# A change to a kernel

A Trainium2 kernel in Tile. Each change is traced through the code before it is run; then its result is given, and at the end why.

## The inputs

From the reference program:

~~~python
D_MODEL = 1024
BATCH = 1
SEQ = 1024
DEPTH = 1
D_CONV = D_MODEL
CONV_A_WIDTH = 3
EXPAND = 2
D_INNER = EXPAND * D_MODEL
HEAD_DIM = 64
N_HEADS = D_INNER // HEAD_DIM
N_GROUPS = 4
D_STATE = 128
SSD_CONV_WIDTH = 4
CHUNK = 128
D_XBC = D_INNER + 2 * N_GROUPS * D_STATE
D_FF = 2816
FFN_CONV_WIDTH = 3
N_IN = 2 * D_MODEL + 3 * D_CONV + D_INNER + D_XBC + N_HEADS
EPS = 1e-5
DT_MIN = 1e-3
DT_MAX = 1e-1
kernel_name = "hybrid_shortconv_ssd_gated_merge_convffn"
_drawn_inputs = setup_inputs
def setup_inputs(seed: int = 0) -> dict:
    key = jax.random.key(seed)
    ks = jax.random.split(key, 24)
    f32 = jnp.float32
    def nrm(k, shape, scale):
        return jax.random.normal(k, shape, f32) * scale
    dt0 = jnp.exp(jax.random.uniform(ks[9], (DEPTH, N_HEADS), f32)
                  * (np.log(DT_MAX) - np.log(DT_MIN)) + np.log(DT_MIN))
    dt_bias = dt0 + jnp.log(-jnp.expm1(-dt0))
    return {
        "x": nrm(ks[0], (BATCH, SEQ, D_MODEL), 1.0),
        "norm_mix_w": 1.0 + nrm(ks[1], (DEPTH, D_MODEL), 0.02),
        "w_in": nrm(ks[2], (DEPTH, D_MODEL, N_IN), D_MODEL ** -0.5),
        "conv_a_w": nrm(ks[3], (DEPTH, CONV_A_WIDTH, D_CONV), CONV_A_WIDTH ** -0.5),
        "w_a_out": nrm(ks[4], (DEPTH, D_CONV, D_MODEL), D_CONV ** -0.5),
        "ssd_conv_w": nrm(ks[5], (DEPTH, SSD_CONV_WIDTH, D_XBC), SSD_CONV_WIDTH ** -0.5),
        "ssd_conv_b": nrm(ks[6], (DEPTH, D_XBC), 0.02),
        "dt_bias": dt_bias,
        "a_log": jnp.log(jax.random.uniform(ks[7], (DEPTH, N_HEADS), f32, 1.0, 16.0)),
        "d_skip": 1.0 + nrm(ks[8], (DEPTH, N_HEADS), 0.02),
        "ssd_norm_w": 1.0 + nrm(ks[10], (DEPTH, D_INNER), 0.02),
        "w_s_out": nrm(ks[11], (DEPTH, D_INNER, D_MODEL), D_INNER ** -0.5),
        "w_o": nrm(ks[12], (DEPTH, D_MODEL, D_MODEL), D_MODEL ** -0.5),
        "norm_ffn_w": 1.0 + nrm(ks[13], (DEPTH, D_MODEL), 0.02),
        "w_up": nrm(ks[14], (DEPTH, D_MODEL, 2 * D_FF), D_MODEL ** -0.5),
        "ffn_conv_w": nrm(ks[15], (DEPTH, FFN_CONV_WIDTH, D_FF), FFN_CONV_WIDTH ** -0.5),
        "ffn_conv_b": nrm(ks[16], (DEPTH, D_FF), 0.02),
        "w_down": nrm(ks[17], (DEPTH, D_FF, D_MODEL), D_FF ** -0.5),
        "final_norm_w": 1.0 + nrm(ks[18], (D_MODEL,), 0.02),
    }
def setup_inputs(seed=0):
    import zlib
    import numpy as np
    out = dict(_drawn_inputs(seed))
    spreads = {}
    factors = {'ssd_conv_b': 4.161,
     'd_skip': 8.0,
     'ssd_norm_w': 5.981,
     'norm_ffn_w': 4.302,
     'ffn_conv_b': 6.617,
     'final_norm_w': 2.902}
    for name, (base, spread) in spreads.items():
        noise = np.random.default_rng([zlib.crc32(name.encode()), seed]).standard_normal(out[name].shape)
        drawn = base * np.exp(spread * noise) if base else spread * noise
        out[name] = __import__('jax').numpy.asarray(drawn.astype(out[name].dtype))
    for name, factor in factors.items():
        out[name] = (out[name] * factor).astype(out[name].dtype)
    return out
~~~

## The kernel

This version passes the check below. Parts that the changes do not touch are left out, as marked.

~~~python
from contextlib import ExitStack
import concourse.bass as bass
import concourse.tile as tile
from concourse import mybir
from concourse._compat import with_exitstack
from concourse.masks import make_identity
F32 = mybir.dt.float32
F32R = mybir.dt.float32r
AF = mybir.ActivationFunctionType
ALU = mybir.AluOpType
PSUM = bass.MemoryType.PSUM
DRAM = bass.MemoryType.DRAM
P = 128
SEQ = 1024
DM = 1024
HALF = 512
NK = DM // P
NG = 4
NH = 32
HG = NH // NG
HD = 64
DFF = 2816
NFF = DFF // P
NCH = SEQ // P
EPS = 1e-5
GA, GS, BA, CA, VA, ZZ, XB, BB, CB = 0, 8, 16, 24, 32, 40, 56, 72, 76
NIN = 80 * P
def f32(ap):
    return ap.bitcast(F32)
# ... lines 30 to 54 left out
):
    nc = tc.nc
    pe, dve, act, pool, sp = nc.tensor, nc.vector, nc.scalar, nc.gpsimd, nc.sync
    def mkpool(name, bufs, **kw):
        return ctx.enter_context(tc.tile_pool(name=name, bufs=bufs, **kw))
    cst = mkpool("cst", 1)
    wp = mkpool("wp", 1)
    big = mkpool("big", 1)
    scr = mkpool("scr", 1)
    dram = mkpool("dram", 1, space=DRAM)
    psm = mkpool("psm", 4, space=PSUM)
    def big_tile(name, dt=F32, shape=(P, 4, HALF)):
        return big.tile(list(shape), dt, tag="big", name=name, bufs=NBIG)
    def s4(name):
        return scr.tile([P, SEQ + 4], F32, tag="s4", name=name, bufs=2)
    def b4(name, shape=(P, SEQ)):
        return scr.tile(list(shape), F32, tag="b4", name=name, bufs=NB4)
    def c2(name, dt=F32):
        return scr.tile([P, HALF], dt, tag="c2", name=name, bufs=NC2)
    def t2(name):
        return scr.tile([P, HALF], F32, tag="t2", name=name, bufs=NT2)
    def w2(name, tag="w", dt=F32R):
        return wp.tile([P, HALF], dt, tag=tag, name=name, bufs=NW if tag == "w" else NWX)
    def row(name, w=2 * P):
        return scr.tile([P, w], F32, tag="row", name=name, bufs=NROW)
    def tiny(name, w=1):
        return scr.tile([P, w], F32, tag="tiny", name=name, bufs=12)
    def mm_tile(name):
        return psm.tile([P, HALF], F32, tag="mm", name=name)
    def sd_tile(name):
        return psm.tile([P, HALF], F32, tag="sd", name=name)
    def const(shape, name, src=None):
        t = cst.tile(shape, F32, name=name)
        if src is not None:
            sp.dma_start(t, src)
        return t
    def split(v, hi, lo, eng=None):
        act.copy(hi, v)
        (eng or pool).tensor_tensor(lo, v, f32(hi), op=ALU.subtract)
    def wsplit(v, name, eng=None, tag="w"):
        hi, lo = w2(f"h_{name}", tag), w2(f"l_{name}", tag)
        split(v, hi, lo, eng)
        return hi, lo
    def load(src, name):
        raw = wp.tile([P, 1024], F32, tag="raw", name=f"raw_{name}", bufs=NRAW)
        sp.dma_start(raw, src)
        return raw
    ident = const([P, P], "ident")
    make_identity(nc, ident)
    nhalf = const([P, 1], "nhalf")
    dve.memset(nhalf, -0.5)
    def rms_rows(src, wb, name, dst, junk=None):
        ss = tiny(f"ss_{name}")
        act.activation(dst if junk is None else junk, src, AF.Square, accum_out=ss)
        rs = tiny(f"rs_{name}")
        dve.tensor_scalar(rs, ss, 1.0 / DM, EPS, op0=ALU.mult, op1=ALU.add)
        r = tiny(f"r_{name}")
        pool.tensor_tensor(r, rs, nhalf, op=ALU.pow)
        dve.scalar_tensor_tensor(dst, src, r, wb, op0=ALU.mult, op1=ALU.mult)
    def transposed(v, name, f=sd_tile):
        pts = []
        for q in range(2):
            pt = (sd_tile, f)[q](f"pt{q}_{name}")
            for k in range(4):
                kk = 4 * q + k
                pe.transpose(pt[:, k * P : (k + 1) * P], v[:, kk * P : (kk + 1) * P], ident)
            pts.append(pt.rearrange("p (k t) -> p k t", k=4))
        return pts
    COMBOS = ("a11", "a12", "a22", "s1", "s2", "s3", "s4")
    def operand(name, first=True):
        names = COMBOS[:2] if first else COMBOS[2:]
        return {
            c: (big_tile(f"{name}{c}h", F32R), big_tile(f"{name}{c}l", F32R)) for c in names
        }
    def fill_first(A, v, t, name):
        ts = slice(t * P, (t + 1) * P)
        for pt, c in zip(transposed(v, name), ("a11", "a12")):
            split(pt, A[c][0][:, :, ts], A[c][1][:, :, ts], dve)
    def fill_second(A, vts, name):
        pts, sls, sm = [], [], []
        for v, t in vts:
            pts.append(transposed(v, f"{name}{t}", mm_tile))
            sls.append(slice(t * P, (t + 1) * P))
        def piece(nm, i, f):
            return f(f"{nm}_{name}{vts[i][1]}").rearrange("p (k t) -> p k t", k=4)
        def wx(nm):
            return w2(nm, "wx", F32)
        def put(c, i, val, eng=dve):
            split(val, A[c][0][:, :, sls[i]], A[c][1][:, :, sls[i]], eng)
        def whole(c, i, f):
            o = piece(c, i, f)
            hi, lo = (f32(t[:, :, sls[i]]) for t in A[c])
            pool.tensor_tensor(o, hi, lo, op=ALU.add)
            return o
# ... lines 149 to 164 left out
        for i in both:
            put("s3", i, s3[i], pool)
            dve.tensor_tensor(a12[i], a12[i], s1[i], op=ALU.subtract)
            put("s4", i, a12[i], pool)
    def product(ps, c, w, start=True, stop=True):
        hi, lo = (t.rearrange("p (k c) -> p k c", k=4) for t in w)
        n = 0
        for wt, ct in ((hi, c[0]), (hi, c[1]), (lo, c[0])):
            for k in range(4):
                pe.matmul(
                    ps, wt[:, k, :], ct[:, k, :],
                    start=(start and n == 0), stop=(stop and n == 11),
                )
                n += 1
    class Pair:
        def __init__(self, A, src1, src2, name):
            self.A, self.src2, self.name = A, src2, name
            self.r1 = load(src1, f"1{name}")
        def prod(self, c, v, nm, f=mm_tile):
            name = self.name
            ps = f(f"p{nm}{name}")
            eng = dve if nm in LO_DVE else pool
            tag = "wx" if nm in ("t4", "b22") else "w"
            product(ps, self.A[c], wsplit(v, f"{nm}{name}", eng, tag))
            return ps
        def first(self, d1):
            self.d1 = d1
            p = self.prod("a11", self.r1[:, :HALF], "b11")
            self.m1 = c2(f"m1{self.name}")
            act.copy(self.m1, p)
            p = self.prod("a12", self.r1[:, HALF:], "b21")
            dve.tensor_tensor(d1[:, :HALF], self.m1, p, op=ALU.add)
            name, b11 = self.name, self.r1[:, :HALF]
            self.r2 = load(self.src2, f"2{name}")
            self.t1, self.t2 = t2(f"t1{name}"), t2(f"t2{name}")
            pool.tensor_tensor(self.t1, self.r2[:, :HALF], b11, op=ALU.subtract)
            pool.tensor_tensor(self.t2, self.r2[:, HALF:], self.t1, op=ALU.subtract)
        def second(self, d2):
            name, m1, d1 = self.name, self.m1, self.d1
            b21, t1, tb = self.r1[:, HALF:], self.t1, self.t2
            b12, b22 = self.r2[:, :HALF], self.r2[:, HALF:]
            p5 = self.prod("s1", t1, "t1", sd_tile)
            p = self.prod("s2", tb, "t2")
            u2 = c2(f"u2{name}")
            dve.tensor_tensor(u2, m1, p, op=ALU.add)
            t3 = t2(f"t3{name}")
            pool.tensor_tensor(t3, b22, b12, op=ALU.subtract)
            p = self.prod("s3", t3, "t3")
            u3 = c2(f"u3{name}")
            dve.tensor_tensor(u3, u2, p, op=ALU.add)
            dve.tensor_tensor(u2, u2, p5, op=ALU.add)
            dve.tensor_tensor(d2[:, HALF:], u3, p5, op=ALU.add)
            pool.tensor_tensor(tb, tb, b21, op=ALU.subtract)
            p = self.prod("a22", tb, "t4", sd_tile)
            dve.tensor_tensor(d1[:, HALF:], u3, p, op=ALU.subtract)
            p = self.prod("s4", b22, "b22", sd_tile)
            dve.tensor_tensor(d2[:, :HALF], u2, p, op=ALU.add)
    def pair(A, src1, src2, name, d1, d2):
        p = Pair(A, src1, src2, name)
        p.first(d1)
        p.second(d2)
    xd_ = [dram.tile([P, 10, SEQ], F32, name=f"ssd_in{g}") for g in range(NG)]
    tad = dram.tile([P, NK, SEQ], F32, name="tad")
    gad = dram.tile([P, NK, SEQ], F32, name="gad")
    gsd = dram.tile([P, NK, SEQ], F32, name="gsd")
    mad = dram.tile([P, NK, SEQ], F32, name="mad")
    acd = dram.tile([P, 2 * P], F32, name="acd")
    ead = dram.tile([P, 2 * P], F32, name="ead")
    ced = dram.tile([P, 2], F32, name="ced")
    hd = dram.tile([NCH, P, DM], F32, name="hd")
    gd = dram.tile([NFF, P, SEQ], F32, name="gd")
    QT = 2 * P
    zeros = const([P, 4], "zeros")
    dve.memset(zeros, 0.0)
    nw = scr.tile([P, DM], F32, tag="nw", name="nw_mix")
    xs = []
    for t in range(0, NCH, 2):
        xt = big_tile(f"x{t}", shape=(P, 2, DM))
        for i in range(2):
            sp.dma_start(xt[:, i, :], x[(t + i) * P : (t + i + 1) * P, :])
            xs.append(xt[:, i, :])
            if t + i == 0:
                sp.dma_start(nw, norm_mix_w.unsqueeze(0).to_broadcast([P, DM]))
    U = operand("u")
    def u_norm(t):
        rms_rows(xs[t], nw, f"x{t}", xs[t], s4(f"sq{t}")[:, :DM])
    for t in range(4):
        u_norm(t)
        fill_first(U, xs[t], t, f"u{t}")
    dt_ps = sd_tile("ps_dt")[:, :QT]
    dt_n = 0
    def dt_weights(v, nm):
        res = []
        for k in range(0, 4, 2):
            hi, lo = (
                w2(f"wdt{nm}{k}{s}")[:, : 2 * 224].rearrange("p (k c) -> p k c", k=2)
                for s in "hl"
            )
            for t in (hi, lo):
                dve.tensor_copy(
                    t, zeros[:, :2].unsqueeze(2).to_broadcast([P, 2, 224])
                )
            split(v[:, k : k + 2, :], hi[:, :, 96:128], lo[:, :, 96:128], dve)
            res.append((hi, lo))
        return res
    def dt_add(w, c, qs):
        nonlocal dt_n
        for q in qs:
            ts = slice((q % 2) * QT, (q % 2 + 1) * QT)
            for wi, ci in ((0, 0), (0, 1), (1, 0)):
                for k in range(4):
                    pe.matmul(
                        dt_ps, w[k // 2][wi][:, k % 2, 96 - 32 * q : 224 - 32 * q],
                        U[c][ci][:, k, ts], start=(dt_n == 0), stop=(dt_n == 95),
                    )
                    dt_n += 1
# ... lines 281 to 300 left out
    tri = const([P, P], "tri")
# ... lines 302 to 317 left out
    dsk = const([P, NH // 2], "dsk", d_skip)
    wns = const([P, NH // 2], "wns", ssd_norm_w)
    ones = const([P, P], "ones")
    dve.memset(ones, 1.0)
    tk = const([P, 3, 2, 4, NH], "tk")
    cdb = const([P, 4, NH, 2], "cdb")
    def decays(ps):
        zt = row("zt")
        dve.tensor_scalar(zt, ps, dtb, None, op0=ALU.add)
        ee = row("ee")
        act.activation(ee, zt, AF.Abs)
        act.activation(ee, ee, AF.Exp, scale=-1.0)
        s1 = row("s1")
        dve.tensor_scalar(s1, ee, 2.0, None, op0=ALU.add)
        dve.reciprocal(s1, s1)
        dve.tensor_tensor(s1, ee, s1, op=ALU.mult)
        s2 = ee
        dve.tensor_tensor(s2, s1, s1, op=ALU.mult)
        pp = row("pp")
        dve.tensor_scalar(pp, s2, 1.0 / 15, None, op0=ALU.mult)
        for k in (13, 11, 9, 7, 5, 3):
            dve.scalar_tensor_tensor(pp, pp, 1.0 / k, s2, op0=ALU.add, op1=ALU.mult)
        dve.scalar_tensor_tensor(pp, pp, 1.0, s1, op0=ALU.add, op1=ALU.mult)
        dve.tensor_scalar(zt, zt, 0.0, None, op0=ALU.max)
        dtv = s1
        dve.scalar_tensor_tensor(dtv, pp, 2.0, zt, op0=ALU.mult, op1=ALU.add)
        la = zt
        dve.tensor_scalar(la, dtv, nega, None, op0=ALU.mult)
        ac = s2
        for c in range(2):
            cs = slice(c * P, (c + 1) * P)
            dve.tensor_tensor_scan(
                ac[:, cs], ones, la[:, cs], 0.0, op0=ALU.mult, op1=ALU.add
            )
        sp.dma_start(acd, ac)
        ac3 = ac.rearrange("h (c l) -> h c l", c=2)
        ea = pp
        act.activation(ea, ac, AF.Exp)
        sp.dma_start(ead, ea)
        dd = la
        dve.tensor_tensor(
            dd.rearrange("h (c l) -> h c l", c=2),
            ac3[:, :, P - 1 : P].to_broadcast([P, 2, P]), ac3, op=ALU.subtract,
        )
        act.activation(dd, dd, AF.Exp)
        dve.tensor_tensor(dd, dd, dtv, op=ALU.mult)
        ce = tiny("ce", 2)
        act.activation(ce, ac3[:, :, P - 1], AF.Exp)
        sp.dma_start(ced, ce)
        sp.dma_start(
            cdb.rearrange("p q h c -> p (q h c)"),
            ced.rearrange("q c -> (q c)").unsqueeze(0).to_broadcast([P, 2 * P]),
        )
        tkf = tk.rearrange("p a c q h -> p (a c q h)")
        for b, arrs in enumerate(((ac, dtv), (dd,))):
            w = len(arrs) * QT
            pt = sd_tile(f"tkp{b}")[:, :w]
            for a, arr in enumerate(arrs):
                for c in range(2):
                    o = (2 * a + c) * P
                    pe.transpose(pt[:, o : o + P], arr[:, c * P : (c + 1) * P], ident)
            act.copy(tkf[:, b * HALF : b * HALF + w], pt)
    def ssd_slot(t):
        return (t // 4, t % 4) if t < 16 else ((t - 16) % 4, 4 + (t - 16) // 4)
    def conv4(ci, t):
        cv = b4(f"cv{t}")
# ... lines 384 to 393 left out
        g, slot = ssd_slot(t)
        sp.dma_start(xd_[g][:, slot, :], cv)
    def xbc_pair(t):
        cis = [s4(f"xbc{t + i}") for i in range(2)]
        for ci in cis:
            pool.memset(ci[:, 0:3], 0.0)
        d = [ci[:, 3 : 3 + SEQ] for ci in cis]
        pair(U, w_in[XB + t], w_in[XB + t + 1], f"xb{t}", *d)
        for i in range(2):
            conv4(cis[i], t + i)
    def z_pair(t):
        zs = [b4(f"z{t + i}") for i in range(2)]
        pair(U, w_in[ZZ + t], w_in[ZZ + t + 1], f"z{t}", *zs)
        for i, z in enumerate(zs):
            th = s4(f"zth{t + i}")[:, :SEQ]
            act.activation(th, z, AF.Tanh, scale=0.5)
            dve.scalar_tensor_tensor(z, th, 1.0, z, op0=ALU.add, op1=ALU.mult)
            sp.dma_start(xd_[(t + i) // 4][:, 6 + (t + i) % 4, :], z)
    def ca_pairs(i0):
        cvs = []
        for i in (i0, i0 + 1):
            cc = b4(f"cc{i}")
            pr = s4(f"pr{i}")
            pool.memset(pr[:, 0:2], 0.0)
            pv = pr[:, 2 : 2 + SEQ]
            pair(U, w_in[CA + i], w_in[VA + i], f"cv{i}", cc, pv)
            dve.tensor_tensor(pv, pv, cc, op=ALU.mult)
            dve.tensor_scalar(cc, pv, caw[:, i, 2:3], None, op0=ALU.mult)
            for j in range(2):
                dve.scalar_tensor_tensor(
                    cc, pr[:, j : j + SEQ], caw[:, i, j : j + 1], cc, op0=ALU.mult, op1=ALU.add
                )
            cvs.append(cc)
        bs = [s4(f"ba{i0 + i}")[:, :SEQ] for i in range(2)]
        pair(U, w_in[BA + i0], w_in[BA + i0 + 1], f"ba{i0}", *bs)
        for i in range(2):
            dve.tensor_tensor(cvs[i], cvs[i], bs[i], op=ALU.mult)
            sp.dma_start(tad[:, i0 + i, :], cvs[i])
    def gate_pair(b, dst, j):
        gt = [b4(f"gt{b + j + i}") for i in range(2)]
        pair(U, w_in[b + j], w_in[b + j + 1], f"g{b + j}", *gt)
        gates_done(gt, dst, j)
    def gates_done(gts, dst, j):
        for i, gt in enumerate(gts):
            act.activation(gt, gt, AF.Tanh, scale=0.5)
            sp.dma_start(dst[:, j + i, :], gt)
    for i, p in enumerate(head):
        d2 = b4(f"gt{2 * i + 1}")
        p.second(d2)
        gates_done((p.d1, d2), gad, 2 * i)
    decays(dt_ps)
    for t in range(0, 24, 2):
        xbc_pair(t)
        if t % 6 == 4:
            z_pair(t // 6 * 4)
            z_pair(t // 6 * 4 + 2)
    for i0 in range(0, NK, 2):
        ca_pairs(i0)
    for j in range(2 * NHEAD, NK, 2):
        gate_pair(GA, gad, j)
    for j in range(0, NK, 2):
        gate_pair(GS, gsd, j)
    def heads(t):
        return t.rearrange("p (h d) -> p h d", h=HG)
    def tiles(t):
        return t.rearrange("p (j l) -> p j l", j=4)
    states = {}
    def ssd_chunk(g, c, yh, yl):
        nm = f"{g}_{c}"
        q, cc = c // 2, c % 2
        hsl = slice(g * HG, (g + 1) * HG)
        cs = slice((c % 4) * P, (c % 4 + 1) * P)
        def per_head(a):
            return tk[:, a, cc, q, hsl].unsqueeze(2).to_broadcast([P, HG, HD])
        def over_tokens(t):
            return t[:, 4 * g : 4 * g + 4].unsqueeze(2).to_broadcast([P, 4, P])
        inp = b4(f"in{nm}", (P, 10, P))
        sp.dma_start(inp, xd_[g][:, :, c * P : (c + 1) * P])
        bt, ct = inp[:, 4, :], inp[:, 5, :]
        m = s4(f"m{nm}")[:, :SEQ].rearrange("p (h l) -> p h l", h=HG)
        h0, ls = q * NH + g * HG, slice(cc * P, (cc + 1) * P)
        sp.dma_start(m, acd[h0 : h0 + HG, ls].unsqueeze(0).to_broadcast([P, HG, P]))
        eb = t2(f"eb{nm}")
        if c > 0:
            for i in range(2):
                sp.dma_start(
                    tiles(eb)[i * HD : (i + 1) * HD],
                    ead[h0 + i : h0 + HG : 2, ls].unsqueeze(0).to_broadcast([HD, 4, P]),
                )
        px = sd_tile(f"px{nm}")
        for j in range(4):
            pe.transpose(px[:, j * P : (j + 1) * P], inp[:, j, :], ident)
        pb = sd_tile(f"pb{nm}")
        pe.transpose(pb[:, 0:P], bt, ident)
        pe.matmul(pb[:, P : 2 * P], bt, ct, start=True, stop=True)
        xd = c2(f"xd{nm}")
        dve.tensor_tensor(heads(xd), heads(px), per_head(1), op=ALU.mult)
        xe = c2(f"xe{nm}")
        act.copy(xe, px)
        pool.tensor_tensor(heads(xe), heads(xe), per_head(2), op=ALU.mult)
        xs = w2(f"xs{nm}", "wx", F32)
        for j in range(4):
            act.activation(
                tiles(xs)[:, j, :], inp[:, j, :], AF.Copy, scale=dsk[:, 4 * g + j : 4 * g + j + 1]
            )
        bk = row(f"bk{nm}", P)
        act.copy(bk, pb[:, 0:P])
        cb = row(f"cb{nm}", P)
        dve.tensor_tensor(cb, pb[:, P : 2 * P], tri, op=ALU.mult)
        for h in range(HG):
            act.activation(
                m[:, h, :], m[:, h, :], AF.Relu, scale=-1.0,
                bias=tk[:, 0, cc, q, g * HG + h : g * HG + h + 1],
            )
        act.activation(m, m, AF.Exp, scale=-1.0)
        dve.tensor_tensor(m, m, cb.unsqueeze(1).to_broadcast([P, HG, P]), op=ALU.mult)
        yield
        st = states.get(g)
        pd = sd_tile(f"pd{nm}")
        for h in range(HG):
            i, j = h % 2, h // 2
            pe.matmul(
                pd[i * HD : (i + 1) * HD, j * P : (j + 1) * P],
                xd[:, h * HD : (h + 1) * HD], m[:, h, :], start=True, stop=True,
            )
        y = eb
        if st is None:
            dve.tensor_tensor(y, pd, xs, op=ALU.add)
        else:
            po = sd_tile(f"po{nm}")
            for j in range(4):
                pe.matmul(
                    po[:, j * P : (j + 1) * P], st[:, j * P : (j + 1) * P], ct,
                    start=True, stop=True,
                )
            dve.tensor_tensor(y, po, eb, op=ALU.mult)
            pool.tensor_tensor(y, y, xs, op=ALU.add)
            dve.tensor_tensor(y, y, pd, op=ALU.add)
        if c < NCH - 1:
            pst = sd_tile(f"pst{nm}")
            pe.matmul(pst, bk, xe, start=True, stop=True)
            sn = c2(f"st{nm}")
            if st is None:
                act.copy(sn, pst)
            else:
                pool.tensor_tensor(
                    heads(sn), heads(st),
                    cdb[:, q, hsl, cc : cc + 1].to_broadcast([P, HG, HD]), op=ALU.mult,
                )
                dve.tensor_tensor(sn, sn, pst, op=ALU.add)
            states[g] = sn
        dve.tensor_tensor(tiles(y), tiles(y), inp[:, 6:10, :], op=ALU.mult)
        act.activation(xs, y, AF.Square)
        dve.tensor_tensor(xs[:, : 2 * P], xs[:, : 2 * P], xs[:, 2 * P :], op=ALU.add)
        dve.tensor_tensor(xs[:, :P], xs[:, :P], xs[:, P : 2 * P], op=ALU.add)
        yield
        pn = sd_tile(f"pn{nm}")
        pe.matmul(pn[:, :1], xs[:, :P], ones[:, :1], start=True, stop=True)
        r = tiny(f"yr{nm}")
        dve.tensor_scalar(r, pn[:, :1], 1.0 / HALF, 4.0 * EPS, op0=ALU.mult, op1=ALU.add)
        pool.tensor_tensor(r, r, nhalf, op=ALU.pow)
        diag = row(f"yd{nm}", P)
        act.activation(diag, ident, AF.Copy, scale=r)
        rb = pn[:, P : 2 * P]
        pe.matmul(rb, ones, diag, start=True, stop=True)
        for j in range(4):
            o = tiles(y)[:, j, :]
            dve.scalar_tensor_tensor(
                o, o, wns[:, 4 * g + j : 4 * g + j + 1], rb, op0=ALU.mult, op1=ALU.mult
            )
        split(tiles(y), yh[:, :, cs], yl[:, :, cs], dve)
        yield
    ta = {}
    def ta_half(hf):
        for q in range(2):
            hi = big_tile(f"tah{hf}{q}", F32R)
            lo = big_tile(f"tal{hf}{q}", F32R)
            for k in range(0, 4, 2):
                raw = load(
                    tad[:, 4 * q + k : 4 * q + k + 2, hf * HALF : (hf + 1) * HALF],
                    f"ta{hf}{q}{k}",
                ).rearrange("p (k t) -> p k t", k=2)
                split(raw, hi[:, k : k + 2, :], lo[:, k : k + 2, :])
            ta[hf, q] = (hi, lo)
    def y_a(j, hf):
        sl = slice(hf * HALF, (hf + 1) * HALF)
        raw = load(w_a_out[j], f"wa{j}{hf}")
        ps = mm_tile(f"ya{j}{hf}")
        for q in range(2):
            w = wsplit(raw[:, q * HALF : (q + 1) * HALF], f"wa{j}{q}{hf}")
            product(ps, ta[hf, q], w, start=q == 0, stop=q == 1)
        gh = t2(f"ga{j}{hf}")
        sp.dma_start(gh, gad[:, j, sl])
        dve.scalar_tensor_tensor(gh, gh, 1.0, ps, op0=ALU.add, op1=ALU.mult)
        sp.dma_start(mad[:, j, sl], gh)
    sacc = {}
    def s_out(g, hf, jp, y):
        raw = load(w_s_out[4 * g + jp], f"ws{g}{jp}{hf}")
        for jj in range(2):
            j = 2 * jp + jj
            ps = mm_tile(f"so{g}{j}{hf}")
            product(ps, y, wsplit(raw[:, jj * HALF : (jj + 1) * HALF], f"ws{g}{j}{hf}"))
            if g == 0 and j % 4 == 0:
                sacc[hf, j // 4] = big_tile(f"sacc{hf}{j // 4}")
            acc = sacc[hf, j // 4][:, j % 4, :]
            if g == 0:
                act.copy(acc, ps)
            else:
                dve.tensor_tensor(acc, acc, ps, op=ALU.add)
    def merge(hf):
        res = []
        for q in range(2):
            hi = big_tile(f"mh{hf}{q}", F32R)
            lo = big_tile(f"ml{hf}{q}", F32R)
            res.append((hi, lo))
        for j in range(0, NK, 2):
            q = j // 4
            hi, lo = res[q]
            sl = slice(hf * HALF, (hf + 1) * HALF)
            gs = b4(f"gs{hf}{j}", (P, 2, HALF))
            sp.dma_start(gs, gsd[:, j : j + 2, sl])
            ma = b4(f"ma{hf}{j}", (P, 2, HALF))
            sp.dma_start(ma, mad[:, j : j + 2, sl])
            for i in range(2):
                k = (j + i) % 4
                acc = sacc[hf, q][:, k, :]
                dve.scalar_tensor_tensor(
                    gs[:, i, :], gs[:, i, :], 1.0, acc, op0=ALU.add, op1=ALU.mult
                )
                dve.tensor_tensor(gs[:, i, :], gs[:, i, :], ma[:, i, :], op=ALU.add)
                split(gs[:, i, :], hi[:, k, :], lo[:, k, :])
        return res
    ta_half(0)
    live, done, y = [], [], None
    NS = NG * NCH
    def fill(n):
        if n < 4:
            y_a(2 * n, 0)
            y_a(2 * n + 1, 0)
            if n == 3:
                ta_half(1)
        elif n % 3 == 0 and n // 3 - 2 < NK:
            y_a(n // 3 - 2, 1)
        if n >= 6:
            g, hf, yy = done[(n - 6) // 4]
            s_out(g, hf, (n - 6) % 4, yy)
    def steps(n):
        nonlocal y
        if n < NS:
            g, c = divmod(n, NCH)
            if c % 4 == 0:
                y = (big_tile(f"yh{g}{c}", F32R), big_tile(f"yl{g}{c}", F32R))
                done.append((g, c // 4, y))
            live.append(ssd_chunk(g, c, *y))
        for ch in reversed(live):
            next(ch)
        if n >= 2 and live:
            live.pop(0)
        fill(n)
    for n in range(NS + 2):
        steps(n)
    hs = {}
    V = operand("v")
    nwf = scr.tile([P, DM], F32, tag="nw", name="nw_ffn")
    sp.dma_start(nwf, norm_ffn_w.unsqueeze(0).to_broadcast([P, DM]))
    def out_proj(mg, t0, nt):
        for n in range(2):
            ns = slice(n * HALF, (n + 1) * HALF)
            pss = [(sd_tile if n == 1 and nt == 4 else mm_tile)(f"wo{n}{t0 + t}") for t in range(nt)]
            for kp in range(4):
                raw = load(w_o[4 * n + kp], f"wo{n}{t0}{kp}")
                ws = [
                    wsplit(
                        raw[:, i * HALF : (i + 1) * HALF], f"wo{n}{t0}{kp}{i}",
                        dve if i == 1 else pool,
                    )
                    for i in range(2)
                ]
                for t in range(nt):
                    tt = (t0 + t) % 4
                    ts = slice(tt * P, (tt + 1) * P)
                    for i in range(2):
                        k = 2 * kp + i
                        mh, ml = (a[:, k % 4, ts] for a in mg[k // 4])
                        wh, wl = ws[i]
                        pe.matmul(pss[t], mh, wh, start=k == 0, stop=False)
                        pe.matmul(pss[t], mh, wl, start=False, stop=False)
                        pe.matmul(pss[t], ml, wh, start=False, stop=k == NK - 1)
            for t in range(nt):
                ht = hs[t0 + t][:, ns]
                dve.scalar_tensor_tensor(ht, pss[t], 0.5, ht, op0=ALU.mult, op1=ALU.add)
    def load_x(hf):
        for tp in range(2):
            t0 = 4 * hf + 2 * tp
            ht = big_tile(f"h{t0}", shape=(P, 2, DM))
            sp.dma_start(ht, x[t0 * P : (t0 + 2) * P, :].rearrange("(t p) c -> p t c", t=2))
            hs[t0], hs[t0 + 1] = ht[:, 0, :], ht[:, 1, :]
    def v_norm(t):
        sp.dma_start(hd[t], hs[t])
        v = b4(f"v{t}")
        rms_rows(hs[t], nwf, f"v{t}", v)
        return v
    mg = merge(0)
    load_x(0)
    out_proj(mg, 0, 4)
    for n in range(NS + 2, NS + 6):
        steps(n)
    mg = merge(1)
    load_x(1)
    for t in range(4):
        fill_first(V, v_norm(t), t, f"v{t}")
    V.update(operand("v", False))
    out_proj(mg, 4, 2)
    fill_second(V, [(v_norm(t), t - 4) for t in (4, 5)], "v")
    out_proj(mg, 6, 2)
    cis, ffn = {}, {}
    def ffn_first(i):
        cis[i] = ci = s4(f"fci{i}")
        pool.memset(ci[:, 0:2], 0.0)
        ffn[i] = Pair(V, w_up[i], w_up[NFF + i], f"up{i}")
        ffn[i].first(ci[:, 2 : 2 + SEQ])
    vs = [(v_norm(t), t - 4) for t in (6, 7)]
    ffn_first(0)
    fill_second(V, vs, "v")
    ffn_first(1)
    for i in range(NFF):
# ... lines 720 to 725 left out
        dve.tensor_scalar(
            cv, ci[:, 2 : 2 + SEQ], fcw[:, i, 2:3], fcb[:, i : i + 1], op0=ALU.mult, op1=ALU.add
        )
        for j in range(2):
            dve.scalar_tensor_tensor(
                cv, ci[:, j : j + SEQ], fcw[:, i, j : j + 1], cv, op0=ALU.mult, op1=ALU.add
            )
        th = ci[:, :SEQ]
        act.activation(th, cv, AF.Tanh)
        dve.scalar_tensor_tensor(cv, th, 1.0, cv, op0=ALU.add, op1=ALU.mult)
        dve.tensor_tensor(cv, cv, h3, op=ALU.mult)
        sp.dma_start(gd[i], cv)
    nwo = scr.tile([P, DM], F32, tag="nw", name="nw_out")
    sp.dma_start(nwo, final_norm_w.unsqueeze(0).to_broadcast([P, DM]))
    KF = NFF // 2
    halves = [slice(0, HALF), slice(HALF, SEQ)]
    def g_block(h, f):
        res = []
        for k0 in range(0, KF, 4):
            n = min(4, KF - k0)
            t = big_tile(f"g{h}{f}{k0}", shape=(P, n, HALF))
            for k in range(n):
                sp.dma_start(t[:, k, :], gd[f * KF + k0 + k][:, halves[h]])
                res.append(t[:, k, :])
        return res
    def b_load(dst, f, k, n=None):
        src = w_down[f * KF + k]
        sp.dma_start(dst, src if n is None else src[:, halves[n]])
    def raw_tile(name):
        return wp.tile([P, 1024], F32, tag="raw", name=f"raw_{name}", bufs=NRAW)
    def a_split(v, i, name, eng):
        if i == 0:
            hl = c2(f"gh{name}", F32R), c2(f"gl{name}", F32R)
        else:
            hl = w2(f"gh{name}", "wx"), w2(f"gl{name}", "wx")
        split(v, *hl, eng)
        return hl
    def sub(o, p, q, eng=dve):
        eng.tensor_tensor(o, p, q, op=ALU.subtract)
    def add(o, p, q, eng=dve):
        eng.tensor_tensor(o, p, q, op=ALU.add)
    def mms(ps, t, k, aa, bb):
        ts = slice(t * P, (t + 1) * P)
        pe.matmul(ps, aa[0][:, ts], bb[0], start=k == 0, stop=False)
        pe.matmul(ps, aa[0][:, ts], bb[1], start=False, stop=False)
        pe.matmul(ps, aa[1][:, ts], bb[0], start=False, stop=k == KF - 1)
    def sweep(name, prep, nprod, late, done, before=None, beside=None):
        banks = [
            [f(f"{name}{i}{t}") for i, f in zip(range(nprod), (mm_tile, sd_tile))]
            for t in range(4)
        ]
        held = []
        for k in range(KF):
            ops = prep(k)
            if k < KF - late:
                for t in range(4):
                    for i in range(nprod):
                        mms(banks[t][i], t, k, *ops[i])
            else:
                held.append((k, ops))
            if beside is not None:
                beside(k)
        if before is not None:
            before()
        for t in range(4):
            for k, ops in held:
                for i in range(nprod):
                    mms(banks[t][i], t, k, *ops[i])
            done(t, *banks[t])
    def rows_pair(t0):
        rt = big_tile(f"r{t0}", shape=(P, 2, DM))
        sp.dma_start(rt, hd[t0 : t0 + 2].rearrange("t p c -> p t c"))
        return [rt[:, 0, :], rt[:, 1, :]]
    sums = {}
    def norm_part(t, n, o):
        sums[t, n] = ss = tiny(f"os{t}{n}")
        act.activation(o, rows[t][:, halves[n]], AF.Square, accum_out=ss)
    def finish(t, n, o):
        norm_part(t, n, o)
        rs = tiny(f"ors{t}")
        add(rs, sums[t, 0], sums[t, 1])
        dve.tensor_scalar(rs, rs, 1.0 / DM, EPS, op0=ALU.mult, op1=ALU.add)
        r = tiny(f"or{t}")
        pool.tensor_tensor(r, rs, nhalf, op=ALU.pow)
        for hs_ in halves:
            o = rows[t][:, hs_]
            dve.scalar_tensor_tensor(o, o, r, nwo[:, hs_], op0=ALU.mult, op1=ALU.mult)
            sp.dma_start(out[t * P : (t + 1) * P, hs_], o)
# ... lines 814 to 817 left out
    def prep1(k):
        a12 = t2(f"a12_{k}")
        sp.dma_start(a12, gd[KF + k][:, halves[0]])
        r = raw_tile(f"d1{k}")
        for f in range(2):
            b_load(r[:, halves[f]], f, k, 0)
        return (
            (a_split(a11[k], 0, f"11_{k}", dve), wsplit(r[:, :HALF], f"d11_{k}")),
            (a_split(a12, 1, f"12_{k}", dve), wsplit(r[:, HALF:], f"d21_{k}")),
        )
    def done1(t, p1, p2):
        act.copy(mt[:, t, :], p1)
        o = rows[t][:, :HALF]
        add(o, o, mt[:, t, :], pool)
        add(o, o, p2)
        norm_part(t, 0, u4[:, t, :])
# ... lines 834 to 848 left out
    def done2(t, q5, q6):
        act.copy(p5[:, t, :], q5)
        add(mt[:, t, :], mt[:, t, :], q6)
        add(u4[:, t, :], mt[:, t, :], p5[:, t, :], pool)
        o = rows[t][:, HALF:]
        add(o, o, u4[:, t, :], pool)
# ... lines 855 to 869 left out
    def done3(t, q7, q4):
        m, o = mt[:, t, :], rows[4 + t]
        add(m, m, q7)
        add(p5[:, t, :], p5[:, t, :], m, pool)
        add(o[:, HALF:], o[:, HALF:], p5[:, t, :], pool)
        sub(m, m, q4)
        add(o[:, :HALF], o[:, :HALF], m)
    def late_rows():
        for t in range(4, 8):
            rt = b4(f"r{t}") if t < 7 else s4(f"r{t}")[:, :DM]
            sp.dma_start(rt, hd[t])
            rows.append(rt)
    sweep("d3", prep3, 2, 1, done3, late_rows)
    def prep4(k):
        a12 = t2(f"a12b_{k}")
        sp.dma_start(a12, gd[KF + k][:, halves[0]])
        r = raw_tile(f"d4{k}")
        b_load(r[:, :HALF], 1, k, 1)
        s2 = w2(f"ds2b_{k}", "wx", F32)
        sub(s2, a11[k], a21[k], pool)
        sub(s2, a22[k], s2)
        sub(a12, a12, s2)
        return ((a_split(a12, 0, f"s4_{k}", dve), wsplit(r[:, :HALF], f"d22_{k}")),)
    def finish_second(k):
        t = k - 4
        if 0 <= t < 4:
            norm_part(4 + t, 0, mt[:, t, :])
            finish(4 + t, 1, p5[:, t, :])
    def done4(t, q3):
        o = rows[t][:, HALF:]
        add(o, o, q3)
        finish(t, 1, q3)
    sweep("d4", prep4, 1, 3, done4, beside=finish_second)
NRAW, NW, NWX, NBIG, NB4, NC2, NT2, NROW = 4, 14, 4, 14, 3, 6, 3, 5
NHEAD = 2
LO_DVE = ("t1", "b22")
def layout(inputs):
    import numpy as np
    def cols(w, kk, n):
        k, m = w.shape
        w = w.reshape(k // (P * kk), kk, P, m // n, n)
        return np.ascontiguousarray(w.transpose(0, 3, 2, 1, 4)).reshape(-1, P, kk * n)
    a = {k: np.asarray(v) for k, v in inputs.items()}
    w_in = a["w_in"][0]
    def chan(w):
        return np.ascontiguousarray(w.reshape(w.shape[0], -1, P).transpose(2, 1, 0))
    return {
        "x": a["x"][0],
        "norm_mix_w": a["norm_mix_w"][0],
        "w_in": cols(w_in[:, :NIN], NK, P),
        "w_dt": cols(w_in[:, NIN:], NK, NH).reshape(P, NK, NH),
        "conv_a_w": chan(a["conv_a_w"][0]),
        "w_a_out": cols(a["w_a_out"][0], NK, P),
        "ssd_conv_w": chan(a["ssd_conv_w"][0]),
        "ssd_conv_b": chan(a["ssd_conv_b"])[:, :, 0],
        "dt_bias": np.tile(a["dt_bias"][0], 4)[:, None],
        "a_log": np.tile(a["a_log"][0], 4)[:, None],
        "d_skip": np.ascontiguousarray(np.repeat(a["d_skip"][0], HD).reshape(NH // 2, P).T),
        "ssd_norm_w": np.ascontiguousarray(a["ssd_norm_w"][0].reshape(NH // 2, P).T),
        "w_s_out": cols(a["w_s_out"][0], 4, P).reshape(16, 2, P, HALF).transpose(0, 2, 1, 3).reshape(16, P, 1024),
        "w_o": cols(a["w_o"][0], 2, 512).reshape(4, 2, P, 1024).transpose(1, 0, 2, 3).reshape(8, P, 1024),
        "norm_ffn_w": a["norm_ffn_w"][0],
        "w_up": cols(a["w_up"][0], NK, P),
        "ffn_conv_w": chan(a["ffn_conv_w"][0]),
        "ffn_conv_b": chan(a["ffn_conv_b"])[:, :, 0],
        "w_down": a["w_down"][0].reshape(NFF, P, DM),
        "final_norm_w": a["final_norm_w"],
    }
def kernel(**inputs):
# ... lines 939 to 945 left out
    for name, a in layout(inputs).items():
        a = np.ascontiguousarray(a)
        arrays[f"in_{name}"] = a
        args.append(
            nc.dram_tensor(f"in_{name}", a.shape, mybir.dt.from_np(a.dtype), kind="ExternalInput").ap()
        )
    args.append(nc.dram_tensor("out_0", (SEQ, DM), F32, kind="ExternalOutput").ap())
# ... lines 953 to 957 left out
~~~

## The check

Each version is built for the chip and then run in the instruction-level simulator with its race detector on. The run must end, and the outputs must be finite and agree with the reference within bounds. A version can fail by a data race, a semaphore race, a deadlock, NaN or inf, wrong values, a read of memory that it has not written, or a refusal by the build. The simulator fills memory that was never written with NaN and refuses most reads of bytes that still belong to an earlier tile. Tile gives a tile its slot at its first write; tiles of one tag take their slots in the order in which the code first writes them, while other ready work may be reordered; a deadlock over slots is found when the kernel is built.

## Change 1, to the kernel above

~~~diff
--- before.py
+++ after.py
@@ -66,7 +66,7 @@
     def big_tile(name, dt=F32, shape=(P, 4, HALF)):
         return big.tile(list(shape), dt, tag="big", name=name, bufs=NBIG)
     def s4(name):
-        return scr.tile([P, SEQ + 4], F32, tag="s4", name=name, bufs=2)
+        return scr.tile([P, SEQ + 4], F32, tag="s4", name=name, bufs=3)
     def b4(name, shape=(P, SEQ)):
         return scr.tile(list(shape), F32, tag="b4", name=name, bufs=NB4)
     def c2(name, dt=F32):
@@ -236,7 +236,7 @@
     QT = 2 * P
     zeros = const([P, 4], "zeros")
     dve.memset(zeros, 0.0)
-    nw = scr.tile([P, DM], F32, tag="nw", name="nw_mix")
+    nw = s4("nw_mix")[:, :DM]
     xs = []
     for t in range(0, NCH, 2):
         xt = big_tile(f"x{t}", shape=(P, 2, DM))
@@ -349,9 +349,11 @@
             dve.tensor_tensor_scan(
                 ac[:, cs], ones, la[:, cs], 0.0, op0=ALU.mult, op1=ALU.add
             )
-        sp.dma_start(acd, ac)
+        na = pp
+        dve.tensor_scalar(na, ac, -1.0, None, op0=ALU.mult)
+        sp.dma_start(acd, na)
         ac3 = ac.rearrange("h (c l) -> h c l", c=2)
-        ea = pp
+        ea = row("ea")
         act.activation(ea, ac, AF.Exp)
         sp.dma_start(ead, ea)
         dd = la
@@ -451,7 +453,7 @@
         ca_pairs(i0)
     for j in range(2 * NHEAD, NK, 2):
         gate_pair(GA, gad, j)
-    for j in range(0, NK, 2):
+    for j in range(0, NK - 2 * NLAST, 2):
         gate_pair(GS, gsd, j)
     def heads(t):
         return t.rearrange("p (h d) -> p h d", h=HG)
@@ -492,19 +494,24 @@
         act.copy(xe, px)
         pool.tensor_tensor(heads(xe), heads(xe), per_head(2), op=ALU.mult)
         xs = w2(f"xs{nm}", "wx", F32)
-        for j in range(4):
-            act.activation(
-                tiles(xs)[:, j, :], inp[:, j, :], AF.Copy, scale=dsk[:, 4 * g + j : 4 * g + j + 1]
-            )
+        if XS_POOL:
+            pool.tensor_tensor(tiles(xs), inp[:, 0:4, :], over_tokens(dsk), op=ALU.mult)
+        else:
+            for j in range(4):
+                act.activation(
+                    tiles(xs)[:, j, :], inp[:, j, :], AF.Copy,
+                    scale=dsk[:, 4 * g + j : 4 * g + j + 1],
+                )
         bk = row(f"bk{nm}", P)
         act.copy(bk, pb[:, 0:P])
         cb = row(f"cb{nm}", P)
         dve.tensor_tensor(cb, pb[:, P : 2 * P], tri, op=ALU.mult)
         for h in range(HG):
-            act.activation(
-                m[:, h, :], m[:, h, :], AF.Relu, scale=-1.0,
-                bias=tk[:, 0, cc, q, g * HG + h : g * HG + h + 1],
-            )
+            a = tk[:, 0, cc, q, g * HG + h : g * HG + h + 1]
+            if h < NRELU:
+                act.activation(m[:, h, :], m[:, h, :], AF.Relu, bias=a)
+            else:
+                dve.tensor_scalar(m[:, h, :], m[:, h, :], a, 0.0, op0=ALU.add, op1=ALU.max)
         act.activation(m, m, AF.Exp, scale=-1.0)
         dve.tensor_tensor(m, m, cb.unsqueeze(1).to_broadcast([P, HG, P]), op=ALU.mult)
         yield
@@ -547,14 +554,14 @@
         dve.tensor_tensor(xs[:, : 2 * P], xs[:, : 2 * P], xs[:, 2 * P :], op=ALU.add)
         dve.tensor_tensor(xs[:, :P], xs[:, :P], xs[:, P : 2 * P], op=ALU.add)
         yield
-        pn = sd_tile(f"pn{nm}")
-        pe.matmul(pn[:, :1], xs[:, :P], ones[:, :1], start=True, stop=True)
+        pn = mm_tile(f"pn{nm}")[:, :1]
+        pe.matmul(pn, xs[:, :P], ones[:, :1], start=True, stop=True)
         r = tiny(f"yr{nm}")
-        dve.tensor_scalar(r, pn[:, :1], 1.0 / HALF, 4.0 * EPS, op0=ALU.mult, op1=ALU.add)
+        dve.tensor_scalar(r, pn, 1.0 / HALF, 4.0 * EPS, op0=ALU.mult, op1=ALU.add)
         pool.tensor_tensor(r, r, nhalf, op=ALU.pow)
         diag = row(f"yd{nm}", P)
         act.activation(diag, ident, AF.Copy, scale=r)
-        rb = pn[:, P : 2 * P]
+        rb = sd_tile(f"rb{nm}")[:, :P]
         pe.matmul(rb, ones, diag, start=True, stop=True)
         for j in range(4):
             o = tiles(y)[:, j, :]
@@ -623,20 +630,19 @@
                 dve.tensor_tensor(gs[:, i, :], gs[:, i, :], ma[:, i, :], op=ALU.add)
                 split(gs[:, i, :], hi[:, k, :], lo[:, k, :])
         return res
-    ta_half(0)
     live, done, y = [], [], None
     NS = NG * NCH
     def fill(n):
-        if n < 4:
-            y_a(2 * n, 0)
-            y_a(2 * n + 1, 0)
-            if n == 3:
-                ta_half(1)
-        elif n % 3 == 0 and n // 3 - 2 < NK:
-            y_a(n // 3 - 2, 1)
-        if n >= 6:
-            g, hf, yy = done[(n - 6) // 4]
-            s_out(g, hf, (n - 6) % 4, yy)
+        for j in range(NK):
+            if YA0[j] == n:
+                y_a(j, 0)
+                if j == NK - 1:
+                    ta_half(1)
+            if YA1[j] == n:
+                y_a(j, 1)
+        if n >= SLAG:
+            g, hf, yy = done[(n - SLAG) // 4]
+            s_out(g, hf, (n - SLAG) % 4, yy)
     def steps(n):
         nonlocal y
         if n < NS:
@@ -649,12 +655,20 @@
             next(ch)
         if n >= 2 and live:
             live.pop(0)
+    for n in range(NEARLY):
+        steps(n)
+        if n < NLAST:
+            j = NK - 2 * (NLAST - n)
+            gate_pair(GS, gsd, j)
+    ta_half(0)
+    for n in range(NEARLY):
         fill(n)
-    for n in range(NS + 2):
+    for n in range(NEARLY, SLAG + 28):
         steps(n)
+        fill(n)
     hs = {}
     V = operand("v")
-    nwf = scr.tile([P, DM], F32, tag="nw", name="nw_ffn")
+    nwf = s4("nw_ffn")[:, :DM]
     sp.dma_start(nwf, norm_ffn_w.unsqueeze(0).to_broadcast([P, DM]))
     def out_proj(mg, t0, nt):
         for n in range(2):
@@ -696,8 +710,9 @@
     mg = merge(0)
     load_x(0)
     out_proj(mg, 0, 4)
-    for n in range(NS + 2, NS + 6):
+    for n in range(SLAG + 28, SLAG + 32):
         steps(n)
+        fill(n)
     mg = merge(1)
     load_x(1)
     for t in range(4):
@@ -735,7 +750,7 @@
         dve.scalar_tensor_tensor(cv, th, 1.0, cv, op0=ALU.add, op1=ALU.mult)
         dve.tensor_tensor(cv, cv, h3, op=ALU.mult)
         sp.dma_start(gd[i], cv)
-    nwo = scr.tile([P, DM], F32, tag="nw", name="nw_out")
+    nwo = s4("nw_out")[:, :DM]
     sp.dma_start(nwo, final_norm_w.unsqueeze(0).to_broadcast([P, DM]))
     KF = NFF // 2
     halves = [slice(0, HALF), slice(HALF, SEQ)]
@@ -900,8 +915,13 @@
         add(o, o, q3)
         finish(t, 1, q3)
     sweep("d4", prep4, 1, 3, done4, beside=finish_second)
-NRAW, NW, NWX, NBIG, NB4, NC2, NT2, NROW = 4, 14, 4, 14, 3, 6, 3, 5
+NRAW, NW, NWX, NBIG, NB4, NC2, NT2, NROW = 4, 14, 4, 14, 3, 6, 3, 6
 NHEAD = 2
+SLAG = 6
+NLAST, NEARLY = 2, 2
+YA0, YA1 = (0, 0, 1, 1, 2, 2, 3, 3), (6, 9, 12, 15, 18, 21, 24, 27)
+NRELU = 8
+XS_POOL = True
 LO_DVE = ("t1", "b22")
 def layout(inputs):
     import numpy as np
~~~

### Trace

1. The hunks in diff order.
   - `s4`: bufs 2 to 3, slots of 4112 bytes.
   - `nw_mix` moves from tag `nw` to `s4`.
   - `decays`: `na = pp` gets -ac and goes to `acd`; `ea` becomes a new `row` tile.
   - The GS gate loop is shortened by `2 * NLAST`.
   - `xs` moves to one Pool multiply over [P,4,128].
   - The Relu drops `scale=-1.0`, with a DVE variant for `h >= NRELU`.
   - `pn` moves to tag `mm`; `rb` gets its own `sd` tile.
   - `ta_half(0)` moves down; `fill` follows `YA0`, `YA1`, `SLAG`.
   - `steps` loses `fill`; `NEARLY` steps run before `ta_half(0)`, with gate pairs between them.
   - `nw_ffn` and `nw_out` move to `s4`; the late loop is rebounded.
   - `NROW` goes 5 to 6; new constants appear.

2. Space. Growth is 4112 (s4) + 1024 (row) - 4096 (nw) = 1040 bytes. Tags: big 14·8192 = 114688, s4 12336, b4 3·5120 = 15360, c2 12288, t2 6144, w 28672, wx 8192, raw 16384, row 6144, tiny 384, in all 220592. Printed constants (ident, tri, ones, tk 3072, cdb 1024, the small ones) and estimates for the convolution weights give about 6.9 KB, so about 227.5 KB against 229376 active bytes. The usual 16 KiB carveout that the Trainium skill gives under "SBUF — State Buffer" would leave 212992, which the version before already exceeds with 219552 in tags alone; the lines that set up the builder (`kernel`) are left out, so that reserve must be smaller there. About 1.9 KB remains on this estimate; the unseen constants leave a small doubt.

3. `nw_mix` in `s4`. It is held from its DMA to the last `rms_rows` on `nw`; each `sq` tile takes another of the 3 slots and is released at once. `nw_ffn` is held until `v_norm(7)`, and no chunk is live by then. `nw_out` plus one late row is two slots. The left-out sweep lines could hold more; nothing printed does.

4. `decays`. `pp` is last read by `dtv`, written before `na`. Rows in use are zt, ee, s1, pp, ea: 5 of 6. Is the sign consistent? `m` now holds -ac_l, and Relu(m + ac_s) equals the old Relu(-ac_l + ac_s). `acd` has no other printed reader, and `ead` still gets exp(ac) from `ea`. Values agree. `NRELU = 8` sends all 8 heads to ScalarE, so the DVE branch never runs.

5. `xs` on Pool: `inp`, `dsk` and `xs` are all SBUF, so the rule against GpSimd on PSUM is kept. `over_tokens(dsk)` gives [P,4,P] with the same columns 4g..4g+3. `pn` and `rb` are separate banks, each a complete start/stop matmul, and `pn` is read by DVE only. Legal.

6. Fill schedule. `YA0` gives j 0,1 at n=0 up to 6,7 at n=3, then `ta_half(1)`; `YA1` gives n=6,9,..,27, as the old `n // 3 - 2`. `s_out` starts at n=6: chunk 3 runs its third stage at n=5. The main loop ends at 33, where chunk 31 finishes; the last is n=37, `done[7]`. These close. Gate pairs: the loop does j=0,2, and n=0 gives j = 8-4 = 4, n=1 gives 6. All covered.

7. Slots across the first interposed pair. After `steps(0)`, chunk 0 holds `inp` (b4), `m` (s4), `xd` and `xe` (c2), `xs` (wx) and `bk`. Its `eb` has no write yet, because `if c > 0` is false. `gate_pair(GS, gsd, 4)` takes two b4 (3 of 3), m1, u2, u3 (c2 5 of 6) and t1, t2, t3 (t2 3 of 3). In wx, `xs` plus t4's pair is 3; b22's pair takes the fourth and one that t4's matmuls release. It fits.

8. The second pair. `steps(1)` runs chunk 1's first stage, then chunk 0's second (`reversed(live)`). Chunk 1 has c=1, so `sp.dma_start(tiles(eb)...)` writes `eb0_1`: t2 slot one. Chunk 0 then writes `y = eb` by `dve.tensor_tensor(y, pd, xs, op=ALU.add)`: t2 slot two. When are they released? y of chunk 0 is last read by `split(tiles(y), yh..., yl...)` in the third stage, which `steps(2)` issues; `eb0_1` becomes y of chunk 1, released in `steps(3)`. Both stay held after `steps(1)`.

9. `gate_pair(GS, gsd, 6)` follows at once, since n=1 < `NLAST`. `Pair.first` writes `self.t1`, taking the third and last slot (`NT2` = 3). Next comes `pool.tensor_tensor(self.t2, self.r2[:, HALF:], self.t1, ...)`. It writes a fourth t2 tile while reading t1, so t1 cannot give up its slot. A free slot needs chunk 0's or chunk 1's y to finish.

10. Can reordering let chunk 0's third stage run early? Big slots alone might allow it: a11 and a12 of U end with `first`, and s1 ends with `p5`, which needs only t1. So the 14 U tiles do not settle it. The third stage begins with `pn = mm_tile(...)`, and tiles of tag `mm` are first written in code order. Ahead of it in `mm` is `prod("s2", tb, "t2")` of this gate pair, whose weights are split from `tb = self.t2`. That product needs the very tile waiting for a slot. `rb` in `sd` likewise stands behind this pair's t4 product, whose operand is also `tb`.

11. The cycle: `self.t2` waits for chunk 0's y to be released; that waits for `split`, which waits for `rb` and `pn`; `pn` waits for the `s2` product's bank; that product waits for `self.t2`. Chunk 1's y offers no way out, its third stage being later still. The t1/t2/t3 tiles cannot be placed ahead of `eb0_1` and y, as first writes within the tag keep code order. Formerly all gate pairs ended before any chunk, so three slots held at most the chunks' eb/y tiles or the pair's.

12. Other tags at that point: b4 has `inp` of chunk 1 plus two gate tiles, 3 of 3; c2 has xd, xe, the state and three more, 6 of 6; wx has two `xs` plus one pair, 4 of 4, with b22's pair following t4's release. Only t2 overflows.

13. Weighing: values, operand rules and schedule indices hold. The t2 demand of four live tiles against three slots is fixed by the code order at n=1 and is met while slots are assigned, before any simulation. The space doubt is small. The forecast is a slot deadlock found when the kernel is built.

Verdict before the run: it deadlocks (chance of passing: 4 in 100).

### Result

The version deadlocked.

~~~text
DeadlockException: Deadlock detected!
Tile m0_4_7268 (needed by I-7269, InstDMACopy from kernel.py::477) is waiting for a slot of tag 's4' of pool 'scr' (bufs=3); all of that tag's slots are held by m0_1_6559, m0_2_6936, m0_3_7091.
Tile t2g14_6655 (needed by I-6657, InstTensorTensor from kernel.py::201) is waiting for a slot of tag 't2' of pool 'scr' (bufs=3); all of that tag's slots are held by eb0_0_6380, eb0_1_6561, t1g14_6654.
Tile raw_wa20_6856 (needed by I-6857, InstDMACopy from kernel.py::100) is waiting for a slot of tag 'raw' of pool 'wp' (bufs=4); all of that tag's slots are held by raw_1g14_6613, raw_2g14_6652, raw_wa00_6778, raw_wa10_6817.
If the tiles on a line above must be live at the same time, raise bufs= for their tag or give some of them another tag.
  line 973, in kernel: with tile.TileContext(nc, schedule_with_timeline_sim=True) as tc:
~~~

## Trying a fix

Steps 8 to 11 found this fault: `t2g14` is `self.t2` of pair 8 + 6, and `eb0_0`, `eb0_1`, `t1g14` are the three holders. The s4 and raw lines follow from it. Both pairs belong after `steps(0)`, where step 7 counts enough slots, without another 2048 bytes.

~~~diff
--- before.py
+++ after.py
@@ -658,7 +658,7 @@
     for n in range(NEARLY):
         steps(n)
-        if n < NLAST:
-            j = NK - 2 * (NLAST - n)
-            gate_pair(GS, gsd, j)
+        if n == 0:
+            for j in range(NK - 2 * NLAST, NK, 2):
+                gate_pair(GS, gsd, j)
     ta_half(0)
     for n in range(NEARLY):
~~~

Both pairs, j = 4 and 6, now meet only chunk 0's first stage: t2 3 of 3, b4 3 of 3, c2 5 of 6. At `steps(2)` t2 holds y of chunks 0 and 1 plus `eb0_2`, three again, each `gh` released before. `s4` needs at most its former two plus one norm row. Values are unchanged. The main doubts are the space total with unseen constants and the left-out lines. Chance of passing: 88 in 100.

The patched version passed the check.

The run confirms that with both pairs after `steps(0)` slots suffice and values agree; the space doubt is settled for the simulator's build, and the patched version was not run on a chip. The patch cures the fault. It gives up the pair between `steps(1)` and `ta_half(0)` but keeps both gate pairs among the early steps. `NLAST` 1 was another place to mend, untested here.

## Why change 1 failed

The rule is the statement under "The check" that first writes of one tag keep code order, together with the slot counts in the code. A tile that waits for a slot therefore blocks every later first write of its tag and whatever is computed from it. Before the change, every gate pair preceded every chunk in the code, so no chunk's tile could take a slot of a tag ahead of a pair's tile.

On a chip. The build stops while the instructions are being ordered, so no program exists and nothing reaches a chip.

The trace in hindsight. The verdict was right. Steps 8 to 11 decided it, and the patched version passed with the room that step 7 counts after `steps(0)`.

Step 11 has one false phrase, "at most the chunks' eb/y tiles or the pair's": `gh = t2(f"ga{j}{hf}")` in `y_a` also took `t2` slots among the chunks.

Step 2 gives "1040 bytes" and rounds `tiny` to 32 bytes a tile but leaves `s4` at 4112. With the same padding an `s4` slot is 4128 and the growth 1056. Its room estimate leaned on left-out constants and on an unseen builder setting; the pass shows that the build accepted the total.

The `wa` loads in the message bear out step 10. They come after the `ta` loads in tag `raw`, so the latter had been split into `big` tiles and given up their slots: the 14 big tiles were not the block.

To carry over. When a block of work is moved between the stages of a generator pipeline, count per tag the tiles the started stages still hold plus those the block needs together. Then check whether the stage that frees them needs a tile of any tag, in SBUF or PSUM, whose first write comes after one of the block's own that would have to wait.
